# Early load of attention A's first head into SBUF shared with the gate weights' even slot

A Trainium2 kernel in raw Bass, reviewed for correctness before it was run.

## The reference

~~~python
import math
import jax, jax.numpy as jnp
from jax import lax
import numpy as np
D_MODEL = 1024
BATCH = 1
SEQ = 2048
DEPTH = 1
DEC_BATCH = 8
DEC_SEQ = 4
PAST_LEN = 512
PAGE_SIZE = 128
H_A = 4
DH_A = 64
DV_A = 2 * DH_A
W_A = H_A * DV_A
H_B = 8
DH_B = 64
W_B = H_B * DH_B
Q_BLOCK = 128
EPS = 1e-6
NEG_INF = -1e30
FORGET_BIAS = 3.0
_SIZES = (2 * H_A * DH_A, 2 * H_A * DH_A, W_A, W_A, W_B, W_B, W_B, H_B, W_B, D_MODEL, D_MODEL)
D_IN = sum(_SIZES)
kernel_name = 'diff_fox_gated_hybrid_step'
def _rms(x):
    xf = x.astype(jnp.float32)
    return (xf * lax.rsqrt(jnp.mean(xf * xf, axis=-1, keepdims=True) + EPS)).astype(x.dtype)
def _alibi_slopes():
    return jnp.asarray(2.0 ** (-8.0 * np.arange(1, H_A + 1) / H_A), jnp.float32)
def _lambda_init(layer):
    return 0.8 - 0.6 * math.exp(-0.3 * layer)
def _layer_inputs(x, c, w_ada, b_ada, w_in, b_f, g_q_a, g_k_a, g_q_b, g_k_b):
    B, T, _ = x.shape
    shift, scale, gate_res = jnp.split(jax.nn.silu(c) @ w_ada + b_ada, 3, axis=-1)
    h = _rms(x) * (1 + scale[:, None, :]) + shift[:, None, :]
    z = h @ w_in
    q_a, k_a, v_a, gate_a, q_b, k_b, v_b, f_b, gate_b, m_a, m_b = jnp.split(
        z, np.cumsum(_SIZES)[:-1].tolist(), axis=-1)
    q_a = _rms(q_a.reshape(B, T, 2, H_A, DH_A)) * g_q_a
    k_a = _rms(k_a.reshape(B, T, 2, H_A, DH_A)) * g_k_a
    v_a = v_a.reshape(B, T, H_A, DV_A)
    q_b = _rms(q_b.reshape(B, T, H_B, DH_B)) * g_q_b
    k_b = _rms(k_b.reshape(B, T, H_B, DH_B)) * g_k_b
    v_b = v_b.reshape(B, T, H_B, DH_B)
    logf = jax.nn.log_sigmoid((f_b + b_f).astype(jnp.float32))
    return q_a, k_a, v_a, gate_a, q_b, k_b, v_b, logf, gate_b, m_a, m_b, gate_res
def _diff_attn(q, k, v, q_pos, k_pos, slopes, lam):
    s = jnp.einsum('bqmhd,bkmhd->bmhqk', q, k, preferred_element_type=jnp.float32) * (DH_A ** -0.5)
    dist = (q_pos[:, None] - k_pos[None, :]).astype(jnp.float32)
    s = jnp.where(dist >= 0, s - slopes[:, None, None] * dist, NEG_INF)
    p = jax.nn.softmax(s, axis=-1)
    p = p[:, 0] - lam * p[:, 1]
    return jnp.einsum('bhqk,bkhd->bqhd', p.astype(v.dtype), v)
def _forgetting_attn(q, k, v, F_q, F_k, q_pos, k_pos):
    s = jnp.einsum('bqhd,bkhd->bhqk', q, k, preferred_element_type=jnp.float32) * (DH_B ** -0.5)
    s = s + jnp.swapaxes(F_q, 1, 2)[..., :, None] - jnp.swapaxes(F_k, 1, 2)[..., None, :]
    s = jnp.where(q_pos[:, None] >= k_pos[None, :], s, NEG_INF)
    p = jax.nn.softmax(s, axis=-1)
    return jnp.einsum('bhqk,bkhd->bqhd', p.astype(v.dtype), v)
def _prompt_mix(q_a, k_a, v_a, q_b, k_b, v_b, logf, slopes, lam):
    B, T = q_a.shape[:2]
    F = jnp.cumsum(logf, axis=1)
    k_pos = jnp.arange(T, dtype=jnp.int32)
    def block(i):
        start = i * Q_BLOCK
        q_pos = start + jnp.arange(Q_BLOCK, dtype=jnp.int32)
        qa = lax.dynamic_slice_in_dim(q_a, start, Q_BLOCK, axis=1)
        qb = lax.dynamic_slice_in_dim(q_b, start, Q_BLOCK, axis=1)
        Fq = lax.dynamic_slice_in_dim(F, start, Q_BLOCK, axis=1)
        return (_diff_attn(qa, k_a, v_a, q_pos, k_pos, slopes, lam),
                _forgetting_attn(qb, k_b, v_b, Fq, F, q_pos, k_pos))
    o_a, o_b = lax.map(block, jnp.arange(T // Q_BLOCK, dtype=jnp.int32))
    o_a = jnp.moveaxis(o_a, 0, 1).reshape(B, T, H_A, DV_A)
    o_b = jnp.moveaxis(o_b, 0, 1).reshape(B, T, H_B, DH_B)
    return o_a, o_b
def _gather_pages(pool, page_table):
    g = pool[page_table]
    return g.reshape(g.shape[0], g.shape[1] * g.shape[2], *g.shape[3:])
def _sample_mix(q_a, k_a, v_a, q_b, k_b, v_b, logf, pool_a_k, pool_a_v, pool_b_k, pool_b_v,
                pool_b_logf, page_table, slopes, lam):
    T = q_a.shape[1]
    ka = jnp.concatenate([_gather_pages(pool_a_k, page_table), k_a], axis=1)
    va = jnp.concatenate([_gather_pages(pool_a_v, page_table), v_a], axis=1)
    kb = jnp.concatenate([_gather_pages(pool_b_k, page_table), k_b], axis=1)
    vb = jnp.concatenate([_gather_pages(pool_b_v, page_table), v_b], axis=1)
    F_past = jnp.cumsum(_gather_pages(pool_b_logf, page_table).astype(jnp.float32), axis=1)
    F_new = F_past[:, -1:, :] + jnp.cumsum(logf, axis=1)
    F_k = jnp.concatenate([F_past, F_new], axis=1)
    past = ka.shape[1] - T
    q_pos = past + jnp.arange(T, dtype=jnp.int32)
    k_pos = jnp.arange(past + T, dtype=jnp.int32)
    o_a = _diff_attn(q_a, ka, va, q_pos, k_pos, slopes, lam)
    o_b = _forgetting_attn(q_b, kb, vb, F_new, F_k, q_pos, k_pos)
    return o_a, o_b
def _merge(x, o_a, o_b, gate_a, gate_b, m_a, m_b, gate_res, g_sub_a, w_out_a, w_out_b, w_o, lam_init):
    B, T = x.shape[:2]
    o_a = _rms(o_a) * g_sub_a * (1.0 - lam_init)
    y_a = (o_a.reshape(B, T, W_A) * jax.nn.silu(gate_a)) @ w_out_a
    y_b = (o_b.reshape(B, T, W_B) * jax.nn.silu(gate_b)) @ w_out_b
    y = (jax.nn.sigmoid(m_a) * y_a + jax.nn.sigmoid(m_b) * y_b) @ w_o
    return x + gate_res[:, None, :] * y
def setup_inputs(seed: int = 0) -> dict:
    key = jax.random.key(seed)
    ks = jax.random.split(key, 32)
    n_pages = PAST_LEN // PAGE_SIZE
    n_used = DEC_BATCH * n_pages
    n_pool = n_used + (n_used + 3) // 4
    def nrm(k, shape, s=1.0):
        return s * jax.random.normal(k, shape, jnp.float32)
    return {
        'x_prompt': nrm(ks[0], (BATCH, SEQ, D_MODEL)),
        'x_sample': nrm(ks[1], (DEC_BATCH, DEC_SEQ, D_MODEL)),
        'cache_a_k': nrm(ks[2], (DEPTH, n_pool, PAGE_SIZE, 2, H_A, DH_A)),
        'cache_a_v': nrm(ks[3], (DEPTH, n_pool, PAGE_SIZE, H_A, DV_A)),
        'cache_b_k': nrm(ks[4], (DEPTH, n_pool, PAGE_SIZE, H_B, DH_B)),
        'cache_b_v': nrm(ks[5], (DEPTH, n_pool, PAGE_SIZE, H_B, DH_B)),
        'cache_b_logf': jax.nn.log_sigmoid(FORGET_BIAS + nrm(ks[6], (DEPTH, n_pool, PAGE_SIZE, H_B))),
        'page_table': jax.random.permutation(ks[7], n_pool)[:n_used].reshape(DEC_BATCH, n_pages).astype(jnp.int32),
        'c_prompt': nrm(ks[8], (BATCH, D_MODEL)),
        'c_sample': nrm(ks[9], (DEC_BATCH, D_MODEL)),
        'w_ada': nrm(ks[10], (DEPTH, D_MODEL, 3 * D_MODEL), D_MODEL ** -0.5),
        'b_ada': nrm(ks[11], (DEPTH, 3 * D_MODEL), 0.1),
        'w_in': nrm(ks[12], (DEPTH, D_MODEL, D_IN), D_MODEL ** -0.5),
        'b_f': FORGET_BIAS + nrm(ks[13], (DEPTH, H_B), 0.5),
        'g_q_a': 1.0 + nrm(ks[14], (DEPTH, DH_A), 0.02),
        'g_k_a': 1.0 + nrm(ks[15], (DEPTH, DH_A), 0.02),
        'g_q_b': 1.0 + nrm(ks[16], (DEPTH, DH_B), 0.02),
        'g_k_b': 1.0 + nrm(ks[17], (DEPTH, DH_B), 0.02),
        'lambda_q1': nrm(ks[18], (DEPTH, DH_A), 0.1),
        'lambda_k1': nrm(ks[19], (DEPTH, DH_A), 0.1),
        'lambda_q2': nrm(ks[20], (DEPTH, DH_A), 0.1),
        'lambda_k2': nrm(ks[21], (DEPTH, DH_A), 0.1),
        'g_sub_a': 1.0 + nrm(ks[22], (DEPTH, DV_A), 0.02),
        'w_out_a': nrm(ks[23], (DEPTH, W_A, D_MODEL), W_A ** -0.5),
        'w_out_b': nrm(ks[24], (DEPTH, W_B, D_MODEL), W_B ** -0.5),
        'w_o': nrm(ks[25], (DEPTH, D_MODEL, D_MODEL), D_MODEL ** -0.5),
    }
def reference(x_prompt, x_sample, cache_a_k, cache_a_v, cache_b_k, cache_b_v, cache_b_logf, page_table,
              c_prompt, c_sample, w_ada, b_ada, w_in, b_f, g_q_a, g_k_a, g_q_b, g_k_b,
              lambda_q1, lambda_k1, lambda_q2, lambda_k2, g_sub_a, w_out_a, w_out_b, w_o):
    slopes = _alibi_slopes()
    xp, xs = x_prompt, x_sample
    st = {n: [] for n in ('kap', 'vap', 'kbp', 'vbp', 'lfp', 'kas', 'vas', 'kbs', 'vbs', 'lfs')}
    for l in range(DEPTH):
        lam_init = _lambda_init(l)
        lam = (jnp.exp(jnp.sum(lambda_q1[l].astype(jnp.float32) * lambda_k1[l].astype(jnp.float32)))
               - jnp.exp(jnp.sum(lambda_q2[l].astype(jnp.float32) * lambda_k2[l].astype(jnp.float32)))
               + lam_init)
        proj = (w_ada[l], b_ada[l], w_in[l], b_f[l], g_q_a[l], g_k_a[l], g_q_b[l], g_k_b[l])
        out = (g_sub_a[l], w_out_a[l], w_out_b[l], w_o[l], lam_init)
        q_a, k_a, v_a, ga, q_b, k_b, v_b, lf, gb, ma, mb, gr = _layer_inputs(xp, c_prompt, *proj)
        o_a, o_b = _prompt_mix(q_a, k_a, v_a, q_b, k_b, v_b, lf, slopes, lam)
        xp = _merge(xp, o_a, o_b, ga, gb, ma, mb, gr, *out)
        st['kap'].append(k_a); st['vap'].append(v_a); st['kbp'].append(k_b)
        st['vbp'].append(v_b); st['lfp'].append(lf)
        q_a, k_a, v_a, ga, q_b, k_b, v_b, lf, gb, ma, mb, gr = _layer_inputs(xs, c_sample, *proj)
        o_a, o_b = _sample_mix(q_a, k_a, v_a, q_b, k_b, v_b, lf, cache_a_k[l], cache_a_v[l], cache_b_k[l],
                               cache_b_v[l], cache_b_logf[l], page_table, slopes, lam)
        xs = _merge(xs, o_a, o_b, ga, gb, ma, mb, gr, *out)
        st['kas'].append(k_a); st['vas'].append(v_a); st['kbs'].append(k_b)
        st['vbs'].append(v_b); st['lfs'].append(lf)
    return (xp, xs,
            jnp.stack(st['kap']), jnp.stack(st['vap']), jnp.stack(st['kbp']), jnp.stack(st['vbp']), jnp.stack(st['lfp']),
            jnp.stack(st['kas']), jnp.stack(st['vas']), jnp.stack(st['kbs']), jnp.stack(st['vbs']), jnp.stack(st['lfs']))
_drawn_inputs = setup_inputs
def setup_inputs(seed=0):
    import zlib
    import numpy as np
    out = dict(_drawn_inputs(seed))
    spreads = {}
    factors = {'cache_b_logf': 4.401,
     'g_q_a': 8.0,
     'g_k_a': 3.031,
     'g_q_b': 8.0,
     'g_k_b': 2.83,
     'lambda_q2': 5.886,
     'lambda_k2': 4.073,
     'g_sub_a': 8.0}
    for name, (base, spread) in spreads.items():
        noise = np.random.default_rng([zlib.crc32(name.encode()), seed]).standard_normal(out[name].shape)
        drawn = base * np.exp(spread * noise) if base else spread * noise
        out[name] = __import__('jax').numpy.asarray(drawn.astype(out[name].dtype))
    for name, factor in factors.items():
        out[name] = (out[name] * factor).astype(out[name].dtype)
    return out
~~~

## The kernel before

This version passed the check below.

Parts that the change does not touch are left out, as marked.

~~~python
from contextlib import ExitStack
import numpy as np
import concourse.bass as bass
from concourse import mybir
P = 128
F32 = mybir.dt.float32
F32R = mybir.dt.float32r
BF16 = mybir.dt.bfloat16
I32 = mybir.dt.int32
ALU = mybir.AluOpType
ACT = mybir.ActivationFunctionType
AX = mybir.AxisListType
ds = bass.ds
D = 1024
KD = D // P
SEQ = 2048
NB, NT = 8, 4
SR = NB * NT
HA, HB, DH, DVA = 4, 8, 64, 128
W = 512
NPG, PG = 4, 128
PAST = NPG * PG
TILES = SEQ // P
HALF = TILES // 2
GROUP = 4
NU = 2 * HA + HB
EPS = 1e-6
NEG = -1e30
LAM_INIT = 0.8 - 0.6
POS = 6
SLOPES = [2.0 ** (-8.0 * (h + 1) / HA) for h in range(HA)]
C_QA, C_KA, C_VA, C_GA = 0, W, 2 * W, 3 * W
C_QB, C_KB, C_VB, C_F = 4 * W, 5 * W, 6 * W, 7 * W
C_GB = C_F + HB
C_M = C_GB + W
class Tally:
    def __init__(self, sem, base=0):
        self.sem, self.base, self.n = sem, base, 0
    def inc(self, ins):
        self.n += 1
        ins.then_inc(self.sem, 1)
# ... lines 42 to 45 left out
def program(nc, t):
    with ExitStack() as ctx:
        k = Store()
        k.nc, k.t, k.ctx = nc, t, ctx
        persistent(k)
        constants(k)
        modulation(k)
        with ExitStack() as c3:
            for half in range(2):
                if half:
                    recycle(k)
                with ExitStack() as c2:
                    rows = HALF * P + (SR if half else 0)
                    k.h_hi = c2.enter_context(nc.sbuf_tensor(f"h_hi{half}", [P, KD, rows], F32R))
                    k.h_lo = c2.enter_context(nc.sbuf_tensor(f"h_lo{half}", [P, KD, rows], F32R))
                    normalise(k, half)
                    if half:
                        gate_buffers(k, c2)
                    project(k, half)
                    if half:
                        att_buffers(k, c3)
# ... lines 67 to 75 left out
def tools(k, ctx, tag):
    nc = k.nc
    def sb(name, shape, dt=F32):
        return ctx.enter_context(nc.sbuf_tensor(f"{tag}_{name}", shape, dt))
    def ps(name, shape, dt=F32):
        return ctx.enter_context(nc.psum_tensor(f"{tag}_{name}", shape, dt))
    def sem(name):
        k.sems.append(nc.alloc_semaphore(f"{tag}_{name}"))
# ... lines 84 to 91 left out
def persistent(k):
# ... lines 93 to 95 left out
    def dram(name, shape, dt=F32):
        return nc.dram_tensor(f"scratch_{name}", shape, dt, kind="Internal").ap()
# ... lines 98 to 170 left out
def modulation(k):
    nc, t = k.nc, k.t
    RING = 3
    NC = 3 * D // 512
    R = SR + 1
# ... lines 176 to 270 left out
def normalise(k, half):
    nc, t = k.nc, k.t
    NG = HALF // GROUP
# ... lines 274 to 384 left out
HI, LO = 0, 1
def three_terms(kts):
    return [((lp, kt), (rp, kt)) for kt in kts for lp, rp in ((HI, HI), (HI, LO), (LO, HI))]
def forget_buffers(k, ctx):
    sb, _, sem = tools(k, ctx, "forget")
    ALL = TILES + 1
# ... lines 391 to 462 left out
def forget_store(k, f, sp):
# ... lines 464 to 470 left out
    for part in (HI, LO):
        sp.dma_start(k.bias_row[part].rearrange("(g r) p -> r g p", g=2), f.rows[part][:].bitcast(F32)).then_inc(f.stored, 16)
def project(k, half):
    nc, t = k.nc, k.t
    T = HALF + half
    R = 4 if T % 2 == 0 else 3
# ... lines 477 to 482 left out
    NM = 0 if half else 4
    tiles = [(c, j, kind, b) for c, (kind, b, _) in enumerate(chunks) for j in range(T)]
    M0 = NM * T
    def rows_of(j):
        return P if j < HALF else SR
    def dram_rows(ap, j):
# ... lines 489 to 501 left out
    stored_before, seen = [], [NM * T // R + 1] * R
    for n, (_, _, kind, _) in enumerate(tiles):
        stored_before.append(list(seen))
        if kind != "q":
            seen[n % R] += 1
    assert M0 % R == 0
    with ExitStack() as ctx:
        sb, ps, sem = tools(k, ctx, f"proj{half}")
        w_raw = sb("w_raw", [P, KD, 512])
        w_parts = k.gate_w.parts if half else [sb("w_hi", [P, 2, KD, 512], F32R), sb("w_lo", [P, 2, KD, 512], F32R)]
        w_stored = [sem("w_stored0"), sem("w_stored1")]
        wf_raw = sb("wf_raw", [P, KD, HB])
        wf_parts = [sb("wf_hi", [P, KD, HB], F32R), sb("wf_lo", [P, KD, HB], F32R)]
        fT = sb("fT", [HB, HALF * P + (SR if half else 0)])
        f_cols = [slice(g * 512, (g + 1) * 512) for g in range(HALF // GROUP)] + ([slice(HALF * P, HALF * P + SR)] if half else [])
        gains = sb("gains", [P, 4, DH])
        z_sb = sb("z_sb", [P, 2, 512])
        sq = sb("sq", [P, 2, 512])
        ss = sb("ss", [P, 8])
# ... lines 521 to 538 left out
        bias = forget_buffers(k, ctx) if half else None
        def hT(part, kt, j):
            return h_parts[part][:, kt, j * P:j * P + rows_of(j)]
        with nc.Block() as block:
            def store_parts(sp, n):
# ... lines 544 to 546 left out
                for part, dst in zip(turned_parts, (k.q_hi, k.q_lo) if kind == "q" else (k.k_hi, k.k_lo)):
                    sp.dma_start(dst[4 * b:4 * b + 4, :, r:r + P].rearrange("u p r -> p u r"),
                                 part[:, i % 2, :, :].bitcast(F32)).then_inc(parts_stored[i % 2], 16)
            def turned_high(act, n):
                i = parts_index[n]
# ... lines 552 to 577 left out
            def _(sp):
# ... lines 579 to 604 left out
                for n, (c, j, kind, b) in enumerate(tiles):
# ... lines 606 to 610 left out
                    elif kind == "v":
                        sp.wait_ge(z_read, M0 + n + 1 + R)
                        sp.dma_start(out_rows("v_ab"[0:2] + "ab"[b], j), src).then_inc(stored[n % R], 16)
                        if n in v_index:
                            i, r = v_index[n], row0 + j * P
                            sp.wait_ge(v_lo_done, i + 1)
                            for part, dst in zip(v_parts, (k.v_hi, k.v_lo)):
                                sp.dma_start(dst[r:r + P, b * W:(b + 1) * W], part[:, i % 2, :].bitcast(F32)).then_inc(v_stored[i % 2], 16)
                    else:
                        sp.wait_ge(norm_done, dve_before[n])
                        if kind == "k":
                            sp.dma_start(out_rows("k_" + "ab"[b], j), src).then_inc(stored[n % R], 16)
                    if half and n == 2:
                        sp.dma_start(bias.b_f[:], t["b_f"].to_broadcast([P, HB])).then_inc(bias.loaded, 16)
                    if half and n == 18:
                        forget_store(k, bias, sp)
                    if n - 1 in parts_index:
                        store_parts(sp, n - 1)
                    if half and c + 1 == len(chunks) and j < KD:
                        sp.wait_ge(z_done, c * T)
                        load_gate_w(k, sp, 0, j)
                    if c + 2 < len(chunks) and 2 * j < KD:
# ... lines 633 to 642 left out
                if half:
                    sp.wait_ge(bias.stored, 80)
            @block.scalar
            def _(act):
                act.sem_inc(z_read, R)
                def keep_w(c, par, at):
                    act.wait_ge(w_split, c * KD + KD)
                    for part in (HI, LO):
                        act.dma_start(k.w_split[at, part].rearrange("o p a n -> p o a n"),
                                      w_parts[part][:, par:par + 1, :, :].bitcast(F32)).then_inc(w_stored[par], 16)
                def mixes(i):
                    for n in range(2 * T):
                        pn = rows_of(n % T)
                        if n % T == 0:
                            keep_w(i * 2 + n // T, n // T, ds(i * 2 + n // T, 1))
                        act.wait_ge(z_done, i * (2 * T) + (n + 1))
                        act.wait_ge(stored[n % R], 16 * (i * (2 * T // R) + (n // R + 1)))
                        nc.scalar.activation(out[0:pn, n % R, :], z[0:pn, n % R, :], ACT.Copy).then_inc(z_read, 1)
                if NM:
                    with act.Fori(0, NM // 2) as i:
                        mixes(i)
                for n, (c, j, kind, b) in enumerate(tiles):
                    pn = rows_of(j)
                    src = z[0:pn, n % R, :]
                    act.wait_ge(z_done, M0 + n + 1)
                    if kind == "raw" and j == 0:
                        keep_w(NM + c, (NM + c) % 2, slice(NM + c, NM + c + 1))
# ... lines 670 to 697 left out
            @block.vector
            def _(dve):
                step = Tally(norm_steps)
                dve.wait_ge(wf_loaded, 16)
                nc.vector.tensor_copy(wf_parts[HI][:], wf_raw[:]).then_inc(wf_split, 1)
                dve.wait_ge(wf_split, 1)
                nc.vector.tensor_tensor(wf_parts[LO][:], wf_raw[:], wf_parts[HI][:].bitcast(F32), ALU.subtract).then_inc(wf_split, 1)
                def split(c, par, kt):
                    dve.wait_ge(w_loaded[kt], 16 * (c + 1))
                    step.inc(nc.vector.tensor_copy(w_parts[HI][:, par, kt, :], w_raw[:, kt, :]))
                    step.wait(dve)
                    nc.vector.tensor_tensor(w_parts[LO][:, par, kt, :], w_raw[:, kt, :],
                                            w_parts[HI][:, par, kt, :].bitcast(F32), ALU.subtract).then_inc(w_split, 1)
                for kt in range(KD):
                    split(0, 0, kt)
                dve.wait_ge(f_made, 1)
                for g, cols in enumerate(f_cols):
                    last = nc.vector.tensor_copy(fT[:, cols], z[0:HB, g, 0:cols.stop - cols.start])
                last.then_inc(f_copied, 1)
                if NM:
                    for kt in range(KD):
                        split(1, 1, kt)
                    with dve.Fori(1, NM // 2) as i:
                        step = Tally(norm_steps, 2 * KD * i)
                        for c in range(2):
                            dve.wait_ge(z_done, i * (2 * T) + (c - 1) * T)
                            dve.wait_ge(w_stored[c], i * 32)
                            for kt in range(KD):
                                split(i * 2 + c, c, kt)
# ... lines 727 to 731 left out
                if NM:
                    dve.wait_ge(z_done, (NM - 1) * T)
                    dve.wait_ge(w_stored[NM % 2], 32 * (NM // 2))
                    for kt in range(KD):
                        split(NM, NM % 2, kt)
# ... lines 737 to 739 left out
                for n, (c, j, kind, b) in enumerate(tiles):
# ... lines 741 to 769 left out
                    if c + 1 < len(chunks) and 2 * j < KD:
                        if j == 0 and M0 + c:
                            dve.wait_ge(z_done, M0 + c * T)
                        if j == 0 and half == 0 and NM + c - 1 < 6:
                            dve.wait_ge(w_stored[(NM + c - 1) % 2], 32 * ((NM + c - 1) // 2 + 1))
                        for kt in range(2 * j, 2 * j + 2):
                            split(NM + c + 1, (NM + c + 1) % 2, kt)
# ... lines 777 to 786 left out
            def _(pe):
                pe.wait_ge(wf_split, 2)
                for g, cols in enumerate(f_cols):
                    last = split_product(nc, z[0:HB, g, 0:cols.stop - cols.start], lambda part, kt: wf_parts[part][:, kt, :],
                                         lambda part, kt: h_parts[part][:, kt, cols], three_terms(range(KD)))
                last.then_inc(f_made, 1)
                pe.wait_ge(f_copied, 1)
                for j in range(T):
                    last = nc.tensor.transpose(ps_f[0:rows_of(j), j * HB:(j + 1) * HB], fT[:, j * P:j * P + rows_of(j)], k.ident[0:HB, 0:HB])
                last.then_inc(f_done, 1)
                def tile(par, j, bank):
                    split_product(nc, z[0:rows_of(j), bank, :], lambda part, kt: hT(part, kt, j),
                                  lambda part, kt: w_parts[part][:, par, kt, :],
                                  three_terms(range(KD))).then_inc(z_done, 1)
                def turn(n):
                    pn = rows_of(tiles[n][1])
                    q = turn_index[n]
                    pe.wait_ge(norm_done, dve_before[n])
                    if q >= 2:
                        pe.wait_ge(t_done, q - 1)
                    for p in range(4):
                        last = nc.tensor.transpose(ps_t[:, q % 2, p, 0:pn], out[0:pn, n % R, p * P:(p + 1) * P],
                                                   k.ident[0:pn, 0:pn])
                    last.then_inc(turned, 1)
                def mixes(i):
                    for c in range(2):
                        pe.wait_ge(w_split, i * (2 * KD) + (c + 1) * KD)
                        for j in range(T):
                            n = c * T + j
# ... lines 816 to 820 left out
                for n, (c, j, kind, b) in enumerate(tiles):
                    if j == 0:
                        pe.wait_ge(w_split, (NM + c + 1) * KD)
                    pe.wait_ge(z_read, M0 + n + 1)
                    tile((NM + c) % 2, j, n % R)
                    if half and n == 9:
                        forget_products(k, bias, pe, ps_f)
                    if half and n == 13:
                        forget_turn(k, bias, pe, ps_f)
                    if n - 1 in turn_index:
                        turn(n - 1)
                if len(tiles) - 1 in turn_index:
                    turn(len(tiles) - 1)
def a_pair(ap):
    return ap[0:2 * HA].rearrange("(m h) d s -> h d m s", m=2)
def att_buffers(k, ctx):
    _, _, sem = tools(k, ctx, "map")
    sb = lambda name, shape, dt: ctx.enter_context(k.nc.sbuf_tensor(f"map_{name}", shape, dt, side="right"))
    a = Store()
    a.q2 = sb("q2", [P, 2, SEQ], F32R)
    a.qm = sb("qm", [P, 2, SEQ], F32R)
    a.k2 = [sb("k2_0", [P, 2, SEQ], F32R)]
    q2, qm, k2 = (x[:].rearrange("p m s -> p (m s)") for x in (a.q2, a.qm, a.k2[0]))
    a.max_q2, a.max_k2, a.max_qm = q2, k2, qm
    a.max_km = [x[:, 3 * 1024:4 * 1024] for x in (q2, qm, k2)]
    a.max_q, a.max_k = ([sem(f"max_{n}{s}") for s in range(3)] for n in "qk")
    a.q_in = [sem(f"q_in{g}") for g in range(TILES // GROUP)]
    a.k_in, a.v_in, a.b_in, a.b_v_in = ([sem(f"{n}{s}") for s in range(2)] for n in ("k_in", "v_in", "b_in", "b_v_in"))
    a.km_first, a.km_rest = sem("km_first"), sem("km_rest")
    k.att = a
def head_buffers(k, ctx):
    a = k.att
    sb = lambda name, shape, dt=F32R: ctx.enter_context(k.nc.sbuf_tensor(f"head_{name}", shape, dt, side="right"))
    a.k2.append(sb("k2_1", [P, 2, SEQ]))
    a.km = [sb(f"km_{b}", [DH + 4, 2, SEQ]) for b in range(2)]
    a.v_hi, a.v_lo = ([sb(f"{n}_{b}", [P, TILES, DVA]) for b in range(2)] for n in ("v_hi", "v_lo"))
    a.bias = [sb(f"bias_{b}", [P, TILES], F32) for b in range(2)]
def load_b(k, sp, u):
    a, s, n = k.att, u % 2, 2 * HA + u
    q_hi, q_lo, k_hi, k_lo = (ap.rearrange("a (b d) s -> (a b) d s", b=2)[n] for ap in (k.q_hi, k.q_lo, k.k_hi, k.k_lo))
    shift, bias = (ap.rearrange("c (u t) p -> u c (t p)", t=TILES)[n] for ap in (k.neg_max, k.bias_row))
    ones = k.pick_rows[0:2]
    q2, k2, qm, km = a.k2[s][:, 0, :], a.k2[s][:, 1, :], a.km[s][:, 0, :], a.km[s][:, 1, :]
    for dst, src in ((q2[0:DH], q_hi), (q2[DH:P], q_lo), (k2[0:DH], k_hi), (k2[DH:P], k_hi),
                     (qm[0:DH], q_hi), (qm[DH:DH + 2], shift), (qm[DH + 2:DH + 4], ones),
                     (km[0:DH], k_lo), (km[DH + 2:DH + 4], bias)):
# ... lines 867 to 873 left out
    shift = a_pair(k.neg_max.rearrange("c (u t) p -> u c (t p)", t=TILES))[h][:, :, cols]
    parts = [(a.q2[0:DH, :, cols], unit(k.q_hi)), (a.q2[DH:P, :, cols], unit(k.q_lo)), (a.qm[0:DH, :, cols], unit(k.q_hi))]
    for dst, src in ([] if shift_only else parts) + ([] if without_shift else [(a.qm[DH:DH + 2, :, cols], shift)]):
        sp.dma_start(dst.bitcast(F32), src).then_inc(a.q_in[g], 16)
def load_k2(k, sp, h):
    a, b = k.att, h % 2
    unit = lambda ap: a_pair(ap.rearrange("a (b d) s -> (a b) d s", b=2))[h]
    for rows in (slice(0, DH), slice(DH, P)):
        sp.dma_start(a.k2[b][rows].bitcast(F32), unit(k.k_hi)).then_inc(a.k_in[b], 16)
def load_km(k, sp, h, first=None):
    a, b = k.att, h % 2
    unit = lambda ap: a_pair(ap.rearrange("a (b d) s -> (a b) d s", b=2))[h]
    if first is not False:
        sp.dma_start(a.bias[b][:], k.bias_col[h]).then_inc(a.km_first if first else a.k_in[b], 16)
    cols = slice(0, 512) if first else slice(0, SEQ) if first is None else slice(512, SEQ)
    sp.dma_start(a.km[b][0:DH, :, cols].bitcast(F32), unit(k.k_lo)[:, :, cols]).then_inc(a.km_first if first else a.k_in[b] if first is None else a.km_rest, 16)
def load_v(k, sp, h):
    a, b = k.att, h % 2
    for dst, src in ((a.v_hi[b], k.v_hi), (a.v_lo[b], k.v_lo)):
        view = src.rearrange("(t p) c -> p t c", p=P)[:, :, h * DVA:(h + 1) * DVA]
        sp.dma_start(dst[:].bitcast(F32), view).then_inc(a.v_in[b], 16)
def gate_buffers(k, ctx):
    sb, _, sem = tools(k, ctx, "gate")
    w = Store()
    w.parts = [sb("w_hi", [P, 2, KD, 512], F32R), sb("w_lo", [P, 2, KD, 512], F32R)]
    w.loaded = [sem("w_loaded0"), sem("w_loaded1")]
    w.chunks = [(k.mixes, c * 512) for c in range(4)] + [(k.gates, 0), (k.gates, W)]
    k.gate_w = w
def load_gate_w(k, sp, c, kt):
    for part in (HI, LO):
        sp.dma_start(k.gate_w.parts[part][:, c % 2, kt, :].bitcast(F32), k.w_split[c, part][:, kt, :]).then_inc(k.gate_w.loaded[c % 2], 16)
UNITS = [m * HA + h for h in range(HA) for m in range(2)] + list(range(2 * HA, NU))
RING = 3
def load_max_q(k, sp, x):
    a, u, s = k.att, UNITS[x // 2], x % RING
    q_u, ql_u = (ap.rearrange("a (b d) s -> (a b) d s", b=2) for ap in (k.q_hi, k.q_lo))
    src, dst = slice(x % 2 * 1024, x % 2 * 1024 + 1024), slice(s * 1024, s * 1024 + 1024)
    if u < 2 * HA:
        for part, rows in ((q_u, slice(0, DH)), (ql_u, slice(DH, P))):
            sp.dma_start(a.max_q2[rows, dst].bitcast(F32), part[u][:, src]).then_inc(a.max_q[s], 16)
        sp.dma_start(a.max_qm[DH:DH + POS, dst].bitcast(F32), k.pick_rows[:, src]).then_inc(a.max_q[s], 16)
    else:
        sp.dma_start(a.max_qm[DH:DH + 2, dst].bitcast(F32), k.pick_rows[0:2, src]).then_inc(a.max_q[s], 16)
    sp.dma_start(a.max_qm[0:DH, dst].bitcast(F32), q_u[u][:, src]).then_inc(a.max_q[s], 16)
def load_max_k(k, sp, x):
# ... lines 919 to 930 left out
def gates_and_maxima(k):
    nc, t, a, gw = k.nc, k.t, k.att, k.gate_w
    T, row0 = HALF + 1, HALF * P
    AQ, AB, NA = DH + POS, DH + 2, 2 * HA
    MM = 3 * KD
    tiles = [(c, j) for c in range(len(gw.chunks)) for j in range(T)]
    NZ = len(tiles)
    segments = [(0, 0), (1, 0), (1, 1)]
    tasks = [(i, u, qh, kh, qt) for i, u in enumerate(UNITS) for qh, kh in segments for qt in range(8 * qh, 8 * qh + 8)]
    NT_, PER = len(tasks), 8 * len(segments)
    NTA = NA * PER
    SLOTS = 3
# ... lines 943 to 945 left out
    START, TAIL = 12.0, 5
# ... lines 947 to 957 left out
    R = 3
    with ExitStack() as ctx:
# ... lines 960 to 973 left out
        with nc.Block() as block:
            @block.sync
            def _(sp):
# ... lines 977 to 983 left out
                for n, (c, j) in enumerate(tiles):
                    if n:
                        store(n - 1)
                    while ahead < len(loads):
# ... lines 988 to 991 left out
                        if free:
                            sp.wait_ge(s_done, free)
                        (load_max_q if what == "q" else load_max_k)(k, sp, x)
                        ahead += 1
                    if c + 1 < len(gw.chunks) and j < KD:
                        if c and j == 0:
                            sp.wait_ge(z_done, c * T)
                        load_gate_w(k, sp, c + 1, j)
                    if n == NZ - TAIL:
                        assert ahead == len(loads) and upto[n - 1] == NT_
                        sp.wait_ge(s_done, NT_)
                        load_k2(k, sp, 0)
                        for g in range(TILES // GROUP):
                            load_q(k, sp, 0, g, without_shift=True)
                store(NZ - 1)
                for s in range(R):
                    sp.wait_ge(stored[s], 16 * len(range(s, NZ, R)))
            @block.scalar
            def _(act):
                def copy(n):
                    act.wait_ge(z_done, n + 1)
                    if n >= R:
                        act.wait_ge(stored[n % R], 16 * (n // R))
# ... lines 1015 to 1017 left out
                    i, u, qh, kh, qt = tasks[x]
                    act.wait_ge(max_done, x + 1)
                    s = s_ps[:, x % SLOTS, 0:width[x]]
                    nc.scalar.activation(s, s, ACT.Exp, bias=neg_top[:, kh, u, qt:qt + 1],
                                         accum_out=sums[:, kh, u, qt:qt + 1]).then_inc(sum_done, 1)
                x = 0
                for n in range(NZ):
                    if n:
                        copy(n - 1)
                    while x < min(upto[n], NTA):
                        total(x)
                        x += 1
                    if n == NZ - TAIL:
                        act.wait_ge(over_done, 1)
                        nc.scalar.activation(over[:], over[:], ACT.Exp).then_inc(scaled, 1)
                        act.wait_ge(over_done, 2)
                        nc.scalar.activation(logs[:], sums[:, 0, :, :], ACT.Ln).then_inc(log_done, 1)
                    if n == NZ - TAIL + 1:
                        act.wait_ge(turned, 1)
                        nc.scalar.activation(rows[HI][:], s_ps[:, 0, 0:2 * P].rearrange("p (g c) -> p g c", g=2), ACT.Copy).then_inc(hi_done, 1)
                    if n == NZ - TAIL + 2:
                        act.wait_ge(lo_done, 1)
                        for part in range(2):
                            act.dma_start(k.neg_max[part].rearrange("(g r) p -> r g p", g=2), rows[part][:].bitcast(F32)).then_inc(shift_stored, 16)
                    if n == NZ - 1:
                        act.wait_ge(shift_stored, 32)
# ... lines 1044 to 1047 left out
            def _(dve):
                def top(x):
                    i, u, qh, kh, qt = tasks[x]
                    dve.wait_ge(s_done, x + 1)
                    nc.vector.tensor_reduce(neg_top[:, kh, u, qt:qt + 1], s_ps[:, x % SLOTS, 0:width[x]], AX.X, ALU.max,
                                            negate=True).then_inc(max_done, 1)
                x = 0
                for n in range(NZ):
# ... lines 1056 to 1058 left out
                    if n == NZ - TAIL:
# ... lines 1060 to 1065 left out
                        nc.vector.tensor_tensor(over[:, 0, :, :], shift[:, 0:NA, late], neg_top[:, 0, 0:NA, late], ALU.subtract)
                        nc.vector.tensor_tensor(over[:, 1, :, :], shift[:, 0:NA, late], neg_top[:, 1, 0:NA, late], ALU.subtract).then_inc(over_done, 1)
                        dve.wait_ge(scaled, 1)
                        dve.wait_ge(sum_done, NTA)
# ... lines 1070 to 1080 left out
            def _(pe):
                def score(x):
# ... lines 1083 to 1095 left out
                    for c0 in range(0, width[x], 512):
# ... lines 1097 to 1106 left out
                        if diag:
                            last = nc.tensor.matmul(s_ps[:, x % SLOTS, width[x] - P:width[x]], k.ident_b[:], k.mask_k[:], start=False, stop=True)
                    last.then_inc(s_done, 1)
                x = 0
                h_parts = [k.h_hi, k.h_lo]
                for n, (c, j) in enumerate(tiles):
# ... lines 1113 to 1121 left out
                    if j == 0:
                        pe.wait_ge(gw.loaded[c % 2], 32 * KD * (c // 2 + 1))
                    if n >= 2:
                        pe.wait_ge(z_read, n - 1)
                    rows_j = slice(j * P, j * P + rows_of(j))
                    for m, ((hp, kt), (wp, _)) in enumerate(three_terms(range(KD))):
                        while x < NT_ and due[x] <= n * MM + m:
                            score(x)
                            x += 1
                        last = nc.tensor.matmul(z[0:rows_of(j), n % 2, :], h_parts[hp][:, kt, rows_j], gw.parts[wp][:, c % 2, kt, :],
                                                start=m == 0, stop=m == MM - 1)
                    last.then_inc(z_done, 1)
def attention_a(k):
    nc, t, a = k.nc, k.t, k.att
    dv = DVA
    o_out = k.o_a[0:SEQ].rearrange("(t p) c -> p t c", p=P)
    NGR = TILES // GROUP
    steps = [(h, g, kt) for h in range(HA) for g in range(NGR) for kt in range(4 * g + 4)]
    N, NH = len(steps), len(steps) // HA
    AHEAD, PR, CR, HR, LATE = 3, 4, 3, 4, 2
    PLACES = 3
# ... lines 1143 to 1148 left out
    AUG = DH + 2
    with ExitStack() as ctx:
        sb, ps, sem = tools(k, ctx, "att_a")
        pf = sb("pf", [P, PR, 2, 512])
        pc = sb("pc", [P, CR, 512])
        p_hi, p_lo = sb("p_hi", [P, HR, 512], F32R), sb("p_lo", [P, HR, 512], F32R)
        o_t = sb("o_t", [P, 2, 512])
        o = sb("o", [P, 4, GROUP, dv])
        s_ps = ps("s_ps", [P, PLACES, 2, 512])
        acc = ps("acc", [P, 2, 512])
        pages_in, lf_in = sem("pages_in"), sem("lf_in")
        ones_in, s_done, p_done, diff_done, hi_act, hi_dve, split_done, pv_done = (
            sem(n) for n in ("ones_in", "s_done", "p_done", "diff_done", "hi_act", "hi_dve", "split_done", "pv_done"))
        acc_read, turned_done, o_done = sem("acc_read"), sem("turned_done"), sem("o_done")
        stored = [sem(f"stored{i}") for i in range(4)]
        with nc.Block() as block:
            @block.sync
            def _(sp):
                def store(G):
                    h, g = G // NGR, G % NGR
                    sp.wait_ge(o_done, G + 1)
                    sp.dma_start(o_out[:, g * GROUP:(g + 1) * GROUP, h * dv:(h + 1) * dv], o[:, G % 4, :, :]).then_inc(stored[G % 4], 16)
                load_km(k, sp, 0, first=True)
                for s in range(2):
                    for m in range(2):
                        sp.dma_start(a.km[s][DH:AUG, m, :].bitcast(F32), k.pick_rows[0:2]).then_inc(ones_in, 16)
                load_v(k, sp, 0)
                load_km(k, sp, 0, first=False)
                load_k2(k, sp, 1)
                load_km(k, sp, 1)
                load_v(k, sp, 1)
                for e in ends:
                    h, g, _ = steps[e]
                    G = group_of(e)
                    sp.wait_ge(s_done, e + 1)
                    if h + 1 < HA:
                        load_q(k, sp, h + 1, g)
                    if G >= 1:
                        store(G - 1)
                    if g == NGR - 1 and h + 2 < HA:
                        sp.wait_ge(p_done, e + 1)
                        load_k2(k, sp, h + 2)
                        load_km(k, sp, h + 2)
                        sp.wait_ge(pv_done, e + 1)
                        load_v(k, sp, h + 2)
                    if g == NGR - 1 and h + 2 == HA:
                        sp.wait_ge(pv_done, e + 1)
                        load_b(k, sp, 0)
                store(HA * NGR - 1)
# ... lines 1198 to 1200 left out
            def _(pool):
                cache_f = t["cache_b_logf"].rearrange("z n r h -> (z n) r h")
                pool.dma_start(k.pages[:], t["page_table"].rearrange("b n -> (b n)").unsqueeze(0)).then_inc(pages_in, 16)
                pool.wait_ge(pages_in, 16)
                with pool.Fori(0, NB) as b:
# ... lines 1206 to 1210 left out
            def _(act):
                def cast(n):
                    w = width(n)
                    act.wait_ge(diff_done, n + 1)
                    if n >= HR:
                        act.wait_ge(pv_done, n - HR + 1)
                    nc.scalar.activation(p_hi[:, n % HR, 0:w], pc[:, n % CR, 0:w], ACT.Copy).then_inc(hi_act, 1)
                def take(m):
                    G = group_of(m)
# ... lines 1220 to 1239 left out
            def _(dve):
                def difference(n):
                    w = width(n)
                    dve.wait_ge(p_done, n + 1)
                    if n >= CR:
                        dve.wait_ge(split_done, n - CR + 1)
                    nc.vector.scalar_tensor_tensor(pc[:, n % CR, 0:w], pf[:, n % PR, 1, 0:w], k.neg_lam[:], pf[:, n % PR, 0, 0:w],
                                                   ALU.mult, ALU.add).then_inc(diff_done, 1)
                def cast(n):
                    w = width(n)
                    dve.wait_ge(diff_done, n + 1)
                    if n >= HR:
                        dve.wait_ge(pv_done, n - HR + 1)
                    nc.vector.tensor_copy(p_hi[:, n % HR, 0:w], pc[:, n % CR, 0:w]).then_inc(hi_dve, 1)
                def low(n):
                    w = width(n)
                    if on_act(n):
                        dve.wait_ge(hi_act, act_casts(n))
                    else:
                        dve.wait_ge(hi_dve, dve_casts(n))
                    if n >= HR:
                        dve.wait_ge(pv_done, n - HR + 1)
                    nc.vector.tensor_tensor(p_lo[:, n % HR, 0:w], pc[:, n % CR, 0:w], p_hi[:, n % HR, 0:w].bitcast(F32),
                                            ALU.subtract).then_inc(split_done, 1)
                def finish(m):
                    G = group_of(m)
# ... lines 1266 to 1272 left out
                        low(n - 1)
                    if not on_act(n):
                        cast(n)
                    if n - LATE - 2 in ends:
                        finish(n - LATE - 2)
                low(N - 1)
                finish(N - 1)
            @block.tensor
            def _(pe):
                pe.wait_ge(ones_in, 64)
                def scores(n):
                    h, g, kt = steps[n]
                    w = width(n)
                    qs, ks = slice((g + 1) * 512 - w, (g + 1) * 512), slice(kt * P, (kt + 1) * P)
                    if n % NH == 0:
                        pe.wait_ge(a.k_in[h % 2], 64 * (h // 2 + 1) - (32 if h % 2 == 0 else 0))
                    if n == 0:
                        pe.wait_ge(a.km_first, 32)
                    if n == 4:
                        pe.wait_ge(a.km_rest, 16)
                    if kt == 0:
                        pe.wait_ge(a.q_in[g], 64 * (h + 1))
                    if n >= PLACES:
                        pe.wait_ge(p_done, n - PLACES + 1)
                    for m in range(2):
                        out = s_ps[:, n % PLACES, m, 0:w]
                        nc.tensor.matmul(out, a.k2[h % 2][:, m, ks], a.q2[:, m, qs], start=True, stop=False)
                        last = nc.tensor.matmul(out, a.km[h % 2][0:AUG, m, ks], a.qm[0:AUG, m, qs], start=False, stop=kt < 4 * g)
                        if kt >= 4 * g:
                            last = nc.tensor.matmul(s_ps[:, n % PLACES, m, 0:P], k.ident_b[:], k.mask_q[:], start=False, stop=True)
                    last.then_inc(s_done, 1)
                def turn(m):
                    G = group_of(m)
# ... lines 1306 to 1311 left out
                for n, (h, g, kt) in enumerate(steps):
# ... lines 1313 to 1316 left out
                    if n % NH == 0:
                        pe.wait_ge(a.v_in[h % 2], 32 * (h // 2 + 1))
                    pe.wait_ge(split_done, n + 1)
                    G = group_of(n)
                    if kt == 0 and G >= 2:
# ... lines 1322 to 1327 left out
                    last = nc.tensor.matmul(out, a.v_hi[h % 2][:, kt, :], lo, start=False, stop=kt == 4 * g + 3, skip_group_check=True)
                    last.then_inc(pv_done, 1)
                turn(N - 1)
def attention_b(k):
# ... lines 1332 to 1334 left out
    NGR = TILES // GROUP
    steps = [(u, g, kt) for u in range(HB) for g in range(NGR) for kt in range(0, 4 * g + 4, 2)]
    N, NS = len(steps), len(steps) // HB
    AHEAD, PLACES, PR, HR, LATE, OR = 2, 3, 4, 4, 1, 8
    AUG = DH + 4
# ... lines 1340 to 1343 left out
    with ExitStack() as ctx:
# ... lines 1345 to 1357 left out
        with nc.Block() as block:
            @block.sync
            def _(sp):
# ... lines 1361 to 1365 left out
                for e in ends:
                    G = group_of(e)
# ... lines 1368 to 1379 left out
            def _(act):
                def take(m):
                    G = group_of(m)
# ... lines 1383 to 1399 left out
            def _(dve):
# ... lines 1401 to 1411 left out
                def finish(m):
                    G = group_of(m)
# ... lines 1414 to 1428 left out
            def _(pe):
# ... lines 1430 to 1449 left out
                def turn(m):
                    G = group_of(m)
# ... lines 1452 to 1481 left out
def out_weights(k, ctx):
# ... lines 1483 to 1485 left out
    w.parts = [ctx.enter_context(nc.sbuf_tensor(f"wo_{n}", [P, 2, W // P, D], F32R, side="right")) for n in ("hi", "lo")]
    w.raw = ctx.enter_context(nc.sbuf_tensor("wo_raw", [P, 2, D], F32, side="right"))
# ... lines 1488 to 1502 left out
def sample(k):
    nc, t = k.nc, k.t
    ROWS = 4 * HB
    KEYS = PAST + SR
    caches = [t[n].rearrange(f"z n r {x} -> (z n) r ({x})") for n, x in (
        ("cache_a_k", "m h d"), ("cache_b_k", "h d"), ("cache_a_v", "h d"), ("cache_b_v", "h d"))]
    NPOOL = caches[0].shape[0]
    TURNS = NB // 2
    with ExitStack() as ctx:
# ... lines 1512 to 1553 left out
        S = {n: sem(n) for n in names}
# ... lines 1555 to 1828 left out
def merge(k):
    nc, t = k.nc, k.t
    KW = W // P
    x_in = {P: t["x_prompt"][0], SR: t["x_sample"].rearrange("b t d -> (b t) d")}
    with ExitStack() as ctx:
# ... lines 1834 to 1855 left out
        S = {n: sem(n) for n in names}
        w_slots = [w_raw[:, 0, :], w_raw[:, 1, :], x[:], out[:]]
        NW = len(w_slots)
# ... lines 1859 to 2095 left out
INPUTS = ["x_prompt", "x_sample", "cache_a_k", "cache_a_v", "cache_b_k", "cache_b_v", "cache_b_logf", "page_table",
          "c_prompt", "c_sample", "w_ada", "b_ada", "w_in", "b_f", "g_q_a", "g_k_a", "g_q_b", "g_k_b",
          "lambda_q1", "lambda_k1", "lambda_q2", "lambda_k2", "g_sub_a", "w_out_a", "w_out_b", "w_o"]
OUTPUTS = [("y_prompt", (1, SEQ, D)), ("y_sample", (NB, NT, D)),
# ... lines 2100 to 2105 left out
def declare(nc, arrays):
    t = {n: nc.dram_tensor(f"in_{n}", a.shape, mybir.dt.from_np(a.dtype), kind="ExternalInput").ap()
         for n, a in arrays.items()}
    for name, shape in OUTPUTS:
        ap = nc.dram_tensor(f"out_{name}", shape, F32, kind="ExternalOutput").ap()
# ... lines 2111 to 2125 left out
~~~

## The change

The K-low, V and bias tiles that attention A needs for head 0 should already be on the chip when that phase starts. The change allocates these buffers before the second half's work and lends them to the projection and gate phases as the even slot of the split weights. Once the fifth of six gate chunks has been multiplied, the Scalar queue fills them with head 0's data while the sixth chunk runs from the odd slot. The split start of `load_km` and its two semaphores go away, and `ones_in` becomes one semaphore per buffer.

~~~diff
--- before.py
+++ after.py
@@ -53,8 +53,9 @@
         with ExitStack() as c3:
             for half in range(2):
                 if half:
                     recycle(k)
+                    first_buffers(k, c3)
                 with ExitStack() as c2:
                     rows = HALF * P + (SR if half else 0)
                     k.h_hi = c2.enter_context(nc.sbuf_tensor(f"h_hi{half}", [P, KD, rows], F32R))
                     k.h_lo = c2.enter_context(nc.sbuf_tensor(f"h_lo{half}", [P, KD, rows], F32R))
@@ -507,9 +508,9 @@
     assert M0 % R == 0
     with ExitStack() as ctx:
         sb, ps, sem = tools(k, ctx, f"proj{half}")
         w_raw = sb("w_raw", [P, KD, 512])
-        w_parts = k.gate_w.parts if half else [sb("w_hi", [P, 2, KD, 512], F32R), sb("w_lo", [P, 2, KD, 512], F32R)]
+        w_parts = k.gate_w.parts if half else [[sb(f"{n}{par}", [P, KD, 512], F32R)[:] for par in range(2)] for n in ("w_hi", "w_lo")]
         w_stored = [sem("w_stored0"), sem("w_stored1")]
         wf_raw = sb("wf_raw", [P, KD, HB])
         wf_parts = [sb("wf_hi", [P, KD, HB], F32R), sb("wf_lo", [P, KD, HB], F32R)]
         fT = sb("fT", [HB, HALF * P + (SR if half else 0)])
@@ -648,9 +649,9 @@
                 def keep_w(c, par, at):
                     act.wait_ge(w_split, c * KD + KD)
                     for part in (HI, LO):
                         act.dma_start(k.w_split[at, part].rearrange("o p a n -> p o a n"),
-                                      w_parts[part][:, par:par + 1, :, :].bitcast(F32)).then_inc(w_stored[par], 16)
+                                      w_parts[part][par].unsqueeze(1).bitcast(F32)).then_inc(w_stored[par], 16)
                 def mixes(i):
                     for n in range(2 * T):
                         pn = rows_of(n % T)
                         if n % T == 0:
@@ -703,12 +704,12 @@
                 dve.wait_ge(wf_split, 1)
                 nc.vector.tensor_tensor(wf_parts[LO][:], wf_raw[:], wf_parts[HI][:].bitcast(F32), ALU.subtract).then_inc(wf_split, 1)
                 def split(c, par, kt):
                     dve.wait_ge(w_loaded[kt], 16 * (c + 1))
-                    step.inc(nc.vector.tensor_copy(w_parts[HI][:, par, kt, :], w_raw[:, kt, :]))
+                    step.inc(nc.vector.tensor_copy(w_parts[HI][par][:, kt, :], w_raw[:, kt, :]))
                     step.wait(dve)
-                    nc.vector.tensor_tensor(w_parts[LO][:, par, kt, :], w_raw[:, kt, :],
-                                            w_parts[HI][:, par, kt, :].bitcast(F32), ALU.subtract).then_inc(w_split, 1)
+                    nc.vector.tensor_tensor(w_parts[LO][par][:, kt, :], w_raw[:, kt, :],
+                                            w_parts[HI][par][:, kt, :].bitcast(F32), ALU.subtract).then_inc(w_split, 1)
                 for kt in range(KD):
                     split(0, 0, kt)
                 dve.wait_ge(f_made, 1)
                 for g, cols in enumerate(f_cols):
@@ -795,9 +796,9 @@
                     last = nc.tensor.transpose(ps_f[0:rows_of(j), j * HB:(j + 1) * HB], fT[:, j * P:j * P + rows_of(j)], k.ident[0:HB, 0:HB])
                 last.then_inc(f_done, 1)
                 def tile(par, j, bank):
                     split_product(nc, z[0:rows_of(j), bank, :], lambda part, kt: hT(part, kt, j),
-                                  lambda part, kt: w_parts[part][:, par, kt, :],
+                                  lambda part, kt: w_parts[part][par][:, kt, :],
                                   three_terms(range(KD))).then_inc(z_done, 1)
                 def turn(n):
                     pn = rows_of(tiles[n][1])
                     q = turn_index[n]
@@ -832,30 +833,37 @@
                 if len(tiles) - 1 in turn_index:
                     turn(len(tiles) - 1)
 def a_pair(ap):
     return ap[0:2 * HA].rearrange("(m h) d s -> h d m s", m=2)
+def first_buffers(k, ctx):
+    sb = lambda name, shape, dt=F32R: ctx.enter_context(k.nc.sbuf_tensor(f"first_{name}", shape, dt, side="right"))
+    k.first_km, k.first_v = sb("km", [P, 2, SEQ]), sb("v", [P, 2, TILES, DVA])
+    k.first_bias = sb("bias", [P, TILES], F32)
 def att_buffers(k, ctx):
     _, _, sem = tools(k, ctx, "map")
     sb = lambda name, shape, dt: ctx.enter_context(k.nc.sbuf_tensor(f"map_{name}", shape, dt, side="right"))
     a = Store()
     a.q2 = sb("q2", [P, 2, SEQ], F32R)
     a.qm = sb("qm", [P, 2, SEQ], F32R)
     a.k2 = [sb("k2_0", [P, 2, SEQ], F32R)]
     q2, qm, k2 = (x[:].rearrange("p m s -> p (m s)") for x in (a.q2, a.qm, a.k2[0]))
+    a.km, a.v_hi, a.v_lo = [k.first_km[:]], [k.first_v[:, HI, :, :]], [k.first_v[:, LO, :, :]]
+    a.bias = [k.first_bias[:]]
     a.max_q2, a.max_k2, a.max_qm = q2, k2, qm
     a.max_km = [x[:, 3 * 1024:4 * 1024] for x in (q2, qm, k2)]
     a.max_q, a.max_k = ([sem(f"max_{n}{s}") for s in range(3)] for n in "qk")
     a.q_in = [sem(f"q_in{g}") for g in range(TILES // GROUP)]
     a.k_in, a.v_in, a.b_in, a.b_v_in = ([sem(f"{n}{s}") for s in range(2)] for n in ("k_in", "v_in", "b_in", "b_v_in"))
-    a.km_first, a.km_rest = sem("km_first"), sem("km_rest")
+    a.ones_in = [sem("ones_in0"), sem("ones_in1")]
     k.att = a
 def head_buffers(k, ctx):
     a = k.att
     sb = lambda name, shape, dt=F32R: ctx.enter_context(k.nc.sbuf_tensor(f"head_{name}", shape, dt, side="right"))
     a.k2.append(sb("k2_1", [P, 2, SEQ]))
-    a.km = [sb(f"km_{b}", [DH + 4, 2, SEQ]) for b in range(2)]
-    a.v_hi, a.v_lo = ([sb(f"{n}_{b}", [P, TILES, DVA]) for b in range(2)] for n in ("v_hi", "v_lo"))
-    a.bias = [sb(f"bias_{b}", [P, TILES], F32) for b in range(2)]
+    a.km.append(sb("km_1", [DH + 4, 2, SEQ]))
+    a.v_hi.append(sb("v_hi_1", [P, TILES, DVA]))
+    a.v_lo.append(sb("v_lo_1", [P, TILES, DVA]))
+    a.bias.append(sb("bias_1", [P, TILES], F32))
 def load_b(k, sp, u):
     a, s, n = k.att, u % 2, 2 * HA + u
     q_hi, q_lo, k_hi, k_lo = (ap.rearrange("a (b d) s -> (a b) d s", b=2)[n] for ap in (k.q_hi, k.q_lo, k.k_hi, k.k_lo))
     shift, bias = (ap.rearrange("c (u t) p -> u c (t p)", t=TILES)[n] for ap in (k.neg_max, k.bias_row))
@@ -879,30 +887,32 @@
     a, b = k.att, h % 2
     unit = lambda ap: a_pair(ap.rearrange("a (b d) s -> (a b) d s", b=2))[h]
     for rows in (slice(0, DH), slice(DH, P)):
         sp.dma_start(a.k2[b][rows].bitcast(F32), unit(k.k_hi)).then_inc(a.k_in[b], 16)
-def load_km(k, sp, h, first=None):
+def load_km(k, sp, h):
     a, b = k.att, h % 2
     unit = lambda ap: a_pair(ap.rearrange("a (b d) s -> (a b) d s", b=2))[h]
-    if first is not False:
-        sp.dma_start(a.bias[b][:], k.bias_col[h]).then_inc(a.km_first if first else a.k_in[b], 16)
-    cols = slice(0, 512) if first else slice(0, SEQ) if first is None else slice(512, SEQ)
-    sp.dma_start(a.km[b][0:DH, :, cols].bitcast(F32), unit(k.k_lo)[:, :, cols]).then_inc(a.km_first if first else a.k_in[b] if first is None else a.km_rest, 16)
+    sp.dma_start(a.bias[b][:], k.bias_col[h]).then_inc(a.k_in[b], 16)
+    sp.dma_start(a.km[b][0:DH, :, :].bitcast(F32), unit(k.k_lo)).then_inc(a.k_in[b], 16)
+def load_ones(k, sp, b):
+    for m in range(2):
+        sp.dma_start(k.att.km[b][DH:DH + 2, m, :].bitcast(F32), k.pick_rows[0:2]).then_inc(k.att.ones_in[b], 16)
 def load_v(k, sp, h):
     a, b = k.att, h % 2
     for dst, src in ((a.v_hi[b], k.v_hi), (a.v_lo[b], k.v_lo)):
         view = src.rearrange("(t p) c -> p t c", p=P)[:, :, h * DVA:(h + 1) * DVA]
         sp.dma_start(dst[:].bitcast(F32), view).then_inc(a.v_in[b], 16)
 def gate_buffers(k, ctx):
     sb, _, sem = tools(k, ctx, "gate")
     w = Store()
-    w.parts = [sb("w_hi", [P, 2, KD, 512], F32R), sb("w_lo", [P, 2, KD, 512], F32R)]
+    first = k.first_km[:].rearrange("p m (a n) -> p (m a) n", n=512), k.first_v[:].rearrange("p s (a t) c -> p (s a) (t c)", t=4)
+    w.parts = [[first[part], sb(n, [P, KD, 512], F32R)[:]] for part, n in ((HI, "w_hi"), (LO, "w_lo"))]
     w.loaded = [sem("w_loaded0"), sem("w_loaded1")]
     w.chunks = [(k.mixes, c * 512) for c in range(4)] + [(k.gates, 0), (k.gates, W)]
     k.gate_w = w
 def load_gate_w(k, sp, c, kt):
     for part in (HI, LO):
-        sp.dma_start(k.gate_w.parts[part][:, c % 2, kt, :].bitcast(F32), k.w_split[c, part][:, kt, :]).then_inc(k.gate_w.loaded[c % 2], 16)
+        sp.dma_start(k.gate_w.parts[part][c % 2][:, kt, :].bitcast(F32), k.w_split[c, part][:, kt, :]).then_inc(k.gate_w.loaded[c % 2], 16)
 UNITS = [m * HA + h for h in range(HA) for m in range(2)] + list(range(2 * HA, NU))
 RING = 3
 def load_max_q(k, sp, x):
     a, u, s = k.att, UNITS[x // 2], x % RING
@@ -1023,8 +1033,14 @@
                 x = 0
                 for n in range(NZ):
                     if n:
                         copy(n - 1)
+                    if n == NZ - T + 1:
+                        act.wait_ge(z_done, NZ - T)
+                        load_km(k, act, 0)
+                        load_ones(k, act, 0)
+                    if n == NZ - T + 2:
+                        load_v(k, act, 0)
                     while x < min(upto[n], NTA):
                         total(x)
                         x += 1
                     if n == NZ - TAIL:
@@ -1127,9 +1143,9 @@
                     for m, ((hp, kt), (wp, _)) in enumerate(three_terms(range(KD))):
                         while x < NT_ and due[x] <= n * MM + m:
                             score(x)
                             x += 1
-                        last = nc.tensor.matmul(z[0:rows_of(j), n % 2, :], h_parts[hp][:, kt, rows_j], gw.parts[wp][:, c % 2, kt, :],
+                        last = nc.tensor.matmul(z[0:rows_of(j), n % 2, :], h_parts[hp][:, kt, rows_j], gw.parts[wp][c % 2][:, kt, :],
                                                 start=m == 0, stop=m == MM - 1)
                     last.then_inc(z_done, 1)
 def attention_a(k):
     nc, t, a = k.nc, k.t, k.att
@@ -1156,10 +1172,10 @@
         o = sb("o", [P, 4, GROUP, dv])
         s_ps = ps("s_ps", [P, PLACES, 2, 512])
         acc = ps("acc", [P, 2, 512])
         pages_in, lf_in = sem("pages_in"), sem("lf_in")
-        ones_in, s_done, p_done, diff_done, hi_act, hi_dve, split_done, pv_done = (
-            sem(n) for n in ("ones_in", "s_done", "p_done", "diff_done", "hi_act", "hi_dve", "split_done", "pv_done"))
+        s_done, p_done, diff_done, hi_act, hi_dve, split_done, pv_done = (
+            sem(n) for n in ("s_done", "p_done", "diff_done", "hi_act", "hi_dve", "split_done", "pv_done"))
         acc_read, turned_done, o_done = sem("acc_read"), sem("turned_done"), sem("o_done")
         stored = [sem(f"stored{i}") for i in range(4)]
         with nc.Block() as block:
             @block.sync
@@ -1167,14 +1183,9 @@
                 def store(G):
                     h, g = G // NGR, G % NGR
                     sp.wait_ge(o_done, G + 1)
                     sp.dma_start(o_out[:, g * GROUP:(g + 1) * GROUP, h * dv:(h + 1) * dv], o[:, G % 4, :, :]).then_inc(stored[G % 4], 16)
-                load_km(k, sp, 0, first=True)
-                for s in range(2):
-                    for m in range(2):
-                        sp.dma_start(a.km[s][DH:AUG, m, :].bitcast(F32), k.pick_rows[0:2]).then_inc(ones_in, 16)
-                load_v(k, sp, 0)
-                load_km(k, sp, 0, first=False)
+                load_ones(k, sp, 1)
                 load_k2(k, sp, 1)
                 load_km(k, sp, 1)
                 load_v(k, sp, 1)
                 for e in ends:
@@ -1278,19 +1289,15 @@
                 low(N - 1)
                 finish(N - 1)
             @block.tensor
             def _(pe):
-                pe.wait_ge(ones_in, 64)
                 def scores(n):
                     h, g, kt = steps[n]
                     w = width(n)
                     qs, ks = slice((g + 1) * 512 - w, (g + 1) * 512), slice(kt * P, (kt + 1) * P)
                     if n % NH == 0:
-                        pe.wait_ge(a.k_in[h % 2], 64 * (h // 2 + 1) - (32 if h % 2 == 0 else 0))
-                    if n == 0:
-                        pe.wait_ge(a.km_first, 32)
-                    if n == 4:
-                        pe.wait_ge(a.km_rest, 16)
+                        pe.wait_ge(a.k_in[h % 2], 64 * (h // 2 + 1))
+                        pe.wait_ge(a.ones_in[h % 2], 32)
                     if kt == 0:
                         pe.wait_ge(a.q_in[g], 64 * (h + 1))
                     if n >= PLACES:
                         pe.wait_ge(p_done, n - PLACES + 1)
~~~

## The check

The check is the build for the chip, then a run in the instruction-level simulator with its race detector on. The run must end, and the outputs must be finite and agree with the reference within bounds. The ways it can end:

A. it passes
B. a data race: two accesses to the same memory (SBUF, PSUM or DRAM) that nothing orders, a PSUM bank conflict among them
C. a semaphore race: a wait that different increments can meet, or an increment or clear that is not ordered with a wait and can change what the wait sees
D. deadlock or hang: instructions wait on each other for ever, whether the build finds the cycle, the simulator stops, or the run times out
E. NaN or inf turns up in an output or on the way
F. wrong values: finite, but they differ from the reference by more than the check allows
G. a read of memory that was never written or still holds another tile's data, or an access out of bounds
H. the build refuses the kernel: no space, an operand or instruction that the hardware rules do not allow, or a check of the builder such as low-precision accumulation
I. the chip stops the program with an error

## The review, before the run

**Reuse of the shared slot.** This is the riskiest part. `first_km` and `first_v` hold gate chunks 0, 2 and 4, because `gw.parts[wp][c % 2]` picks the slot.
- T is 9 and there are six chunks, so NZ = 54. Chunk 4 is tiles 36 to 44.
- The loads come at n = 46 and n = 47, behind `act.wait_ge(z_done, NZ - T)`, that is 45. `copy(45)` has by then already waited for 46.
- `z_done` rises once per tile on its last matmul, so every PE read of the even slot is over.
- The last SP write into the even slot is chunk 4's, issued while c = 3. PE waited for it with `gw.loaded[c % 2], 32 * KD * (c // 2 + 1)`. Chunk 5's loads go to the odd slot, which is separate memory in `c2`.

**Handover from the projection.** The first gate chunk goes into slot 0 during the last projection chunk, behind `sp.wait_ge(norm_done, dve_before[n])`. This is unchanged. It needs that last chunk to be odd, and the version before relied on the same parity.

**Views.** `first_km` is 2 × 2048 floats per partition and becomes [P, 8, 512]. `first_v` is 2 × 16 × 128 with t = 4 and also becomes [P, 8, 512]. Both merges are contiguous. `w_parts[part][par].unsqueeze(1)` has the same [P, 1, KD, 512] shape as the old slice. In the visible `Fori` bodies the slot index stays a Python integer.

**DRAM sources are ready.**
- `k_lo`, `v_hi` and `v_lo` come from `project`, where SP waits for `parts_stored` and `v_stored` at the end of its section.
- `pick_rows` is already read by the max loads.
- `bias_col` has no visible writer. In `gates_and_maxima`, `shift_stored` counts only the two `neg_max` stores, and the index is the head alone, which fits an ALiBi constant made earlier.

**Semaphores.**
- `k_in[0]` gets 32 from `load_k2` on SP and 32 from `load_km` on ACT. PE waits for `64 * (h // 2 + 1)`, so all four DMAs must land whatever their order. The Trainium skill's DMA page says issue order does not give completion order, so waiting for the full total is what matters.
- Head 2's increments come only after `s_done` and `p_done` of head 0's end, hence after PE's first wait. Head 2 then needs 128 and gets it.
- `k_in[1]` gets 64 per head.
- `v_in[0]` gets 32 from ACT, then 32 for head 2.
- Each `ones_in[b]` gets 32 once, and the waits ask for 32.
- The bias DMA is inside `k_in`, so ACT's exponentials are ordered through `s_done`.
- `q_in` and `k_in[0]` already crossed from this block to `attention_a`, so the newly crossing semaphores follow an existing pattern.

**Deadlock.** The added ACT wait is weaker than the `copy` just before it. PE, DVE and SP gain no dependence on the new loads inside the gate block.

**Stale rows.** `a.km[0]` now has 128 rows instead of 68, and rows 68 and up hold old weights. Attention A reads `0:AUG` with AUG = 66: `load_km` writes 64 rows and `load_ones` two, for both m. `load_b` adds rows 66 and 67 and still finds ones in rows 64 and 65. Attention B defines `AUG = DH + 4`; its matmul lines are not shown, but that name has no purpose other than this slice.

**Overlap with the max ring.** `max_km` and the other max buffers live in q2, qm and k2, not in the first buffers.

**Space.** Attention A's total is unchanged at about 128 KiB on the right. The projection and gate phases grow only by the 64-byte bias. `normalise` of the second half now runs with 32 KiB less: 66 KiB of h plus 32 KiB leaves roughly 110 KiB of the 208 KiB usable figure on the Trainium skill's SBUF page, before persistent tensors. Its buffers are not shown. Right-side buffers are freed in reverse order with `c3`.

**Numerics.** The data and arithmetic are the same; only load time and address change.

The place that deserves the least trust is the SBUF room in `normalise`, followed by any unshown attention B slice of `a.km` that takes all rows.

A 82%, B 4%, C 2%, D 2%, E 1%, F 3%, G 2%, H 4%, I 0%.
Forecast: A.

## The result

The version passed the check. It also gave the right result on a Trainium2 chip.

## Why

The version passed the simulator check with its race detector on, and it was right on a Trainium2 chip. No run with a part left out is shown, so the reasons below come from the code.

**The lent even slot.** `first_km` and `first_v` are both the even slot of the gate weights and the home of head 0's data.
- There are 6 gate chunks of T = 9 tiles, so NZ = 54. The even slot serves chunks 0, 2 and 4, and chunk 4 is tiles 36 to 44.
- PE raises `z_done` on the last matmul of each tile. `act.wait_ge(z_done, NZ - T)` asks for 45, so every read of chunk 4 is over before `load_km(k, act, 0)` is issued.
- At that point, n = 46, `copy(45)` has already waited for 46, so the explicit wait only states what already holds.
- Chunk 4's own DMA writes had landed before PE read them, by `pe.wait_ge(gw.loaded[c % 2], 32 * KD * (c // 2 + 1))`. The old writes are thus ordered before the new ones through PE and `z_done`.
- The arrangement rests on parity. With five or seven chunks the last one would sit in the even slot, and the same loads would overwrite weights being multiplied. Placing the loads a chunk earlier without a matching wait would do the same. Neither was run.

**DMAs that outlive their block.** **DMAs waited for after their block.** The ACT queue issues the loads in the gate block, and PE waits for them in `attention_a`. In the code printed, no wait in the gate block is on their semaphores. The destinations stay allocated, because they are entered on `c3` by `first_buffers(k, c3)`, so leaving `c2` does not free them. On `c2`, they would not stay allocated for the next phase. This was not run.

**One semaphore, two queues.** `k_in[0]` receives 32 from `load_k2` on SP and 32 from `load_km` on ACT, in either order.
- The wait is now `64 * (h // 2 + 1)`, the full sum, so only all four completions meet it.
- Had the old `- (32 if h % 2 == 0 else 0)` stayed, the wait for head 0 would have asked for only 32 of the 64. This was not run.
- Head 2's loads into the slot come after `s_done` and `p_done` for head 0's last step, so they cannot help to meet the first wait.
- The bias load counts in `k_in` as well, so scores that signal `s_done` also cover the bias.

**Rows that hold old weights.** `first_km` has 128 rows where the old buffer had 68. Attention A reads `0:AUG` with AUG = 66. `load_km` writes 64 of these rows and `load_ones` the other two, for both m. The rows above are not in that slice.

**Views and space.** The gate view of each buffer is 8 × 512 floats per partition, which matches 2 × 2048 and 2 × 16 × 128. Attention A's buffers total about 128 KiB on the right side before and after. The second `normalise` has 32 KiB more live beside it, and the build accepted that.

**Not settled.** No timing is shown, so whether the early load gains anything is open. Attention B's matmul lines, the writer of `bias_col` and the buffers of `normalise` are among the lines left out. The pass supports them, but their ordering cannot be read here.

## On a chip

A simulator pass leaves open the order in which DMAs from the SP and ACT queues finish on the chip. By the Trainium skill's page "DMA: Bandwidth & Descriptors", only the full semaphore count shows that the data has landed, and the code waits for that full count. The chip run gave the right result, but nothing shown says how many completion orders it covered.

## The review in hindsight

The forecast was right. The deciding step was the count for the shared slot: chunk 4 is tiles 36 to 44, the loads stand behind `z_done` of 45, and chunk 5 uses separate memory. The second was "all four DMAs must land whatever their order" for `k_in[0]`, which closed the case for a semaphore race.

One line was loose. "`load_b` adds rows 66 and 67 and still finds ones in rows 64 and 65" holds only for the half that `load_b` names `km`, which is `a.km[s][:, 1, :]`. Its `qm` is `a.km[s][:, 0, :]`, where `(qm[DH:DH + 2], shift)` replaces the ones in rows 64 and 65, and ones go to rows 66 and 67. The conclusion stands, because every row from 0 to 67 is either written by `load_b` or holds ones from `load_ones`.

The review also checked what the in-flight DMAs read. It noted that right-side buffers are freed with `c3`, but did not tie this to the DMAs that PE waits for only in `attention_a`. The doubt about room in `normalise` was fair, and the build answered it.

## What to carry to other kernels

When a buffer is lent to an earlier phase and refilled before that phase ends, count which slot the last trip uses and show that the refill is ordered after the last read of the lent slot and the last write into it. Check that the buffer's allocation outlives every DMA still in flight when the block closes. When DMAs from two queues raise one semaphore, wait for the full sum, since a partial count does not say which transfer has landed, and check that no later DMA can raise the semaphore before that wait is met.
